# A change to a kernel

A Trainium2 kernel in Tile for eight cores. Each change is traced through the code before it is run; then its result is given, and at the end why.

## The inputs

From the reference program:

~~~python
D_MODEL = 1024
BATCH = 1
SEQ = 128
DEPTH = 2
DEC_BATCH = 1
DEC_SEQ = 256
PAST_LEN = 128
GRID_W = 64
N_MIXERS = 2
N_CONV_LAYERS = (DEPTH + 1) // 2
N_MLA_LAYERS = DEPTH // 2
N_MOD = 6
CONV_WIDTH = 31
CONV_PAD = CONV_WIDTH // 2
N_HEADS = 16
QK_NOPE_DIM = 128
ROPE_DIM = 64
QK_HEAD_DIM = QK_NOPE_DIM + ROPE_DIM
V_HEAD_DIM = 128
Q_LORA_RANK = 512
KV_LORA_RANK = 256
AXIS_ROPE_DIM = ROPE_DIM // 2
ROPE_BASE = 10000.0
Q_BLOCK = 128
D_FF = 2816
N_EXPERTS = 8
TOP_K = 2
D_FF_EXPERT = 1536
EPS = 1e-6
F32 = jnp.float32
kernel_name = 'hybrid_conv_mla_diffusion_step'
_drawn_inputs = setup_float32
def setup_float32(seed: int = 0) -> dict:
    key = jax.random.key(0)
    ks = iter(jax.random.split(key, 48))
    D = D_MODEL
    NC = N_CONV_LAYERS
    NM = N_MLA_LAYERS
    def w(shape, fan_in, mult=1.0):
        return jax.random.normal(next(ks), shape, F32) * (mult * fan_in ** -0.5)
    def gain(shape):
        return 1.0 + 0.1 * jax.random.normal(next(ks), shape, F32)
    def bias(shape):
        return 0.02 * jax.random.normal(next(ks), shape, F32)
    def nrm(shape):
        return jax.random.normal(next(ks), shape, F32)
    return {
        'x_prompt': nrm((BATCH, SEQ, D)),
        'x_sample': nrm((DEC_BATCH, DEC_SEQ, D)),
        'c': nrm((DEC_BATCH, D)),
        'cache_ckv': nrm((DEC_BATCH, NM, PAST_LEN, KV_LORA_RANK)),
        'cache_krope': nrm((DEC_BATCH, NM, PAST_LEN, ROPE_DIM)),
        'c_ctx': nrm((D,)),
        'ada_w': w((DEPTH, D, N_MOD * D), D, 0.5),
        'ada_b': bias((DEPTH, N_MOD * D)),
        'norm1_g': gain((DEPTH, D)),
        'norm2_g': gain((DEPTH, D)),
        'conv_pw1': w((NC, D, 2 * D), D),
        'conv_dw': w((NC, CONV_WIDTH, D), CONV_WIDTH),
        'conv_dw_b': bias((NC, D)),
        'conv_ln_g': gain((NC, D)),
        'conv_ln_b': bias((NC, D)),
        'conv_pw2': w((NC, D, D), D),
        'ffn_w1': w((NC, D, D_FF), D),
        'ffn_w3': w((NC, D, D_FF), D),
        'ffn_w2': w((NC, D_FF, D), D_FF),
        'mla_wdq': w((NM, D, Q_LORA_RANK), D),
        'mla_q_norm_g': gain((NM, Q_LORA_RANK)),
        'mla_wuq': w((NM, Q_LORA_RANK, N_HEADS * QK_HEAD_DIM), Q_LORA_RANK),
        'mla_wdkv': w((NM, D, KV_LORA_RANK + ROPE_DIM), D),
        'mla_kv_norm_g': gain((NM, KV_LORA_RANK)),
        'mla_wukv': w((NM, KV_LORA_RANK, N_HEADS * (QK_NOPE_DIM + V_HEAD_DIM)), KV_LORA_RANK),
        'mla_q_qk_g': gain((NM, QK_HEAD_DIM)),
        'mla_k_qk_g': gain((NM, QK_HEAD_DIM)),
        'mla_wo': w((NM, N_HEADS * V_HEAD_DIM, D), N_HEADS * V_HEAD_DIM),
        'moe_router': w((NM, D, N_EXPERTS), D),
        'moe_w1': w((NM, N_EXPERTS, D, D_FF_EXPERT), D),
        'moe_w3': w((NM, N_EXPERTS, D, D_FF_EXPERT), D),
        'moe_w2': w((NM, N_EXPERTS, D_FF_EXPERT, D), D_FF_EXPERT),
    }
def setup_float32(seed=0):
    import zlib
    import numpy as np
    out = dict(_drawn_inputs(seed))
    spreads = {}
    factors = {'cache_ckv': 3.126,
     'cache_krope': 4.005,
     'conv_dw_b': 3.602,
     'conv_ln_b': 5.497,
     'mla_q_norm_g': 5.183,
     'mla_q_qk_g': 4.236,
     'mla_k_qk_g': 7.446}
    for name, (base, spread) in spreads.items():
        noise = np.random.default_rng([zlib.crc32(name.encode()), seed]).standard_normal(out[name].shape)
        drawn = base * np.exp(spread * noise) if base else spread * noise
        out[name] = __import__('jax').numpy.asarray(drawn.astype(out[name].dtype))
    for name, factor in factors.items():
        out[name] = (out[name] * factor).astype(out[name].dtype)
    return out
def setup_inputs():
    return {k: jnp.asarray(v).astype(jnp.bfloat16) for k, v in setup_float32(0).items()}
~~~

## The kernel

This version passes the check below. Parts that the changes do not touch are left out, as marked.

~~~python
import numpy as np
import concourse.bass as bass
import concourse.tile as tile
from concourse import mybir
A = mybir.AluOpType
AF = mybir.ActivationFunctionType
AX = mybir.AxisListType
BF = mybir.dt.bfloat16
FH = mybir.dt.float16
F32 = mybir.dt.float32
F32R = mybir.dt.float32r
I32 = mybir.dt.int32
U32 = mybir.dt.uint32
RG = [list(range(8))]
ALL = ("core_a", "core_b", "hbm")
EPS = 1e-6
MAGIC = float(0x5F3759DF)
def input_shard_spec():
    return {
        "c": (None, ALL),
        "c_ctx": (ALL,),
        "ada_w": (None, ALL, None),
# ... lines 23 to 34 left out
def _consts():
# ... lines 36 to 45 left out
    C = np.ones((64, 384), np.float32)
    S = np.zeros((64, 384), np.float32)
# ... lines 48 to 55 left out
    C = np.concatenate([C, C], 0)
    S = np.concatenate([S, S], 0)
# ... lines 58 to 70 left out
def kernel(tc: tile.TileContext, ins: dict, outs: list) -> None:
    nc = tc.nc
    V, S, G, T = nc.vector, nc.scalar, nc.gpsimd, nc.tensor
# ... lines 74 to 78 left out
    def dep(inst, after):
        if after is not None:
            tc.add_manual_dep(inst.ins, after.ins.name,
                              mybir.DependencyInfo(mybir.DependencyClass.Sync, mybir.DependencyReason.DATA),
                              reason="gate")
        return inst
    with tc.sbuf_pool(name="w", bufs=1) as wp, tc.sbuf_pool(name="act", bufs=1) as ap, \
            tc.psum_pool(name="psa", bufs=4) as pa, tc.psum_pool(name="psb", bufs=2) as pb, \
            tc.psum_pool(name="pst", bufs=2) as pt:
        def big(name, shape, dt=BF):
            half = shape[1] * (shape[2] if len(shape) > 3 else 1) * shape[-1] <= 1536
            return ap.tile(shape, dt, name=name, tag="bigh" if half else "big6", bufs=4 if half else 2)
        def mmp(name, shape=(128, 384), dt=F32):
            return pa.tile(list(shape), dt, name=name, tag="mm")
        def stp(name, shape=(128, 48), dt=F32):
            return pb.tile(list(shape), dt, name=name, tag="st")
        def tpp(name, shape, dt=BF):
            return pt.tile(list(shape), dt, name=name, tag="tp")
        def hdt(name, dt=BF):
            return ap.tile([128, 512], dt, name=name, tag="hd", bufs=12)
        def xch(pairs, pat, kind="repeat"):
            with tc.collective(replica_groups=RG, shared_outs=[d for d, _ in pairs], sems=len(pairs)) as cc:
                incs = [cc.remote_dma_broadcast_einops(d, s_, remote_sem=r, **{kind: pat})
                        for (d, s_), r in zip(pairs, cc.sems)]
                for (d, _), r, inc in zip(pairs, cc.sems, incs):
                    cc.wait_inc(r, inc, acquire=[d])
        def ag(dst, src, pat):
            with tc.collective(replica_groups=RG, shared_outs=[dst], sems=1) as cc:
                (r,) = cc.sems
                inc = cc.remote_dma_broadcast_einops(dst, src, remote_sem=r, repeat=pat)
                cc.wait_inc(r, inc, acquire=[dst])
        def a2a(dst, src, pat="R p S f -> S p R f"):
            with tc.collective(replica_groups=RG, shared_outs=[dst], sems=1) as cc:
                (r,) = cc.sems
                inc = cc.remote_dma_broadcast_einops(dst, src, remote_sem=r, rearrange=pat)
                cc.wait_inc(r, inc, acquire=[dst])
        def bc(ap_, n):
            return ap_.unsqueeze(2).broadcast_to([ap_.shape[0], ap_.shape[1], n])
        def bmid(ap_, n):
            return ap_.unsqueeze(1).broadcast_to([ap_.shape[0], n, ap_.shape[1]])
        ident = wp.tile([128, 128], BF, name="ident")
        cond = wp.tile([128, 2], BF, name="cond")
        nc.sync.dma_start(out=cond[:, 0:1], in_=ins["c_ctx"][:].unsqueeze(1))
        nc.sync.dma_start(out=cond[:, 1:2], in_=ins["c"][0, :].unsqueeze(1))
        adapw = wp.tile([128, 4096], BF, name="adapw", tag="sh_f")
        ada0 = adapw[:, 0:2048]
        pw1 = adapw[:, 2048:4096].rearrange("p (k n) -> p k n", k=8)
        nc.sync.dma_start(out=ada0, in_=ins["ada_w"][0, :, 0:2048])
        nc.sync.dma_start(out=ident[:], in_=cid_d[:, :])
        v2 = wp.tile([128, 128], BF, name="v2")
# ... lines 129 to 134 left out
        v1 = wp.tile([128, 128], BF, name="v1")
# ... lines 136 to 138 left out
        v3 = wp.tile([32, 128], BF, name="v3")
        row = lambda t, k: ins[t][0, :].rearrange("(m p) -> m p", p=128)
        def const(name, val, rows=128, shape=(128, 128)):
            t = wp.tile(list(shape), BF, name=name)
            V.memset(t[:], val)
            return t
        dmy = wp.tile([128, 4], F32, name="dmy")
        V.memset(dmy[:], 1.0)
        epsb = wp.tile([128, 2], F32, name="epsb")
# ... lines 148 to 150 left out
        u = wp.tile([128, 432], BF, name="u")
# ... lines 152 to 160 left out
        identh = wp.tile([128, 128], FH, name="identh")
        V.tensor_copy(identh[:], ident[:])
        def warm(n, src=None, after=None):
            ps = stp("warm", (128, 512))
            src = wrm[:, 0:512] if src is None else src
            cols = src.free_size()
            for _ in range(n):
                dep(T.matmul(ps[:, 0:cols], lhsT=wrm[0:src.shape[0], 0:128], rhs=src, start=True, stop=True), after)
        def table(fn, src):
            if fn == AF.Abs_reciprocal_sqrt:
                S.activation(dmy[0:src.shape[0], 0:1], src, fn, scale=0.0, bias=dmy[0:src.shape[0], 1:2])
            else:
                S.activation(dmy[0:src.shape[0], 0:1], src, fn, scale=0.0)
        ARS = AF.Abs_reciprocal_sqrt
        def rsq_act(out, v, scale, eps=0):
            return S.activation(out, v, ARS, bias=epsb[0:v.shape[0], eps:eps + 1], scale=scale)
        def rsqrt(name, v, n, eng=V):
            y = ap.tile([128, n], F32, name="ry" + name, tag="ry", bufs=2)
            t = ap.tile([128, n], F32, name="rt" + name, tag="rt", bufs=2)
            eng.tensor_scalar(y[:].bitcast(I32), v.bitcast(I32), -0.5, MAGIC, A.mult, A.add)
            for _ in range(2):
                eng.tensor_tensor(t[:], y[:], y[:], A.mult)
                eng.scalar_tensor_tensor(t[:], t[:], -0.5, v, A.mult, A.mult)
                eng.scalar_tensor_tensor(y[:], t[:], 1.5, y[:], A.add, A.mult)
            return y
        table(AF.Tanh, dmy[:, 1:2])
        th = wp.tile([128, 2], F32, name="cth")
        S.activation(th[:], cond[:], AF.Tanh, scale=0.5)
        cs = wp.tile([128, 2], BF, name="cs")
        V.scalar_tensor_tensor(th[:], th[:], 1.0, cond[:], A.add, A.mult)
        V.tensor_scalar(cs[:], th[:], 0.5, None, A.mult)
        table(ARS, th[:, 0:1])
        warm(6)
        pse = stp("pse", (128, 16, 2))
        for m in range(16):
            T.matmul(pse[:, m, :], lhsT=ada0[:, 128 * m:128 * m + 128], rhs=cs[:], start=True, stop=True)
        pe = wp.tile([128, 32], F32, name="pe")
        pe_i = V.tensor_copy(pe[:], pse[:].rearrange("p m c -> p (m c)"))
        me8 = wp.tile([128, 8, 32], F32, name="me8")
        ag(me8[:], pe[:], "R p f -> S p R f")
        vT = wp.tile([128, 3, 128], F32, name="vT")
# ... lines 202 to 206 left out
        dwh = wp.tile([128, 31], F32, name="dwh")
        V.tensor_scalar(dwh[:], dwT, 0.5, None, A.mult)
        diag = wp.tile([128, 31, 128], BF, name="diag", tag="sh_c")
        def mkdiag(eng, k):
            return eng.tensor_scalar(diag[:, k, :], ident[:], dwT[:, k:k + 1], 0.5, A.mult, A.mult)
        ss = wp.tile([128, 3], F32, name="ss")
        junk = ap.tile([128, 1024], BF, name="junk", tag="xt")
        junk2 = wp.tile([128, 1024], BF, name="junk2", tag="sh_e")
# ... lines 215 to 218 left out
        dep(nc.sync.dma_start(out=pw1[:, :, 128:256], in_=pw1v[:, :, bass.ds(pid * 128 + 1024, 128)]), pe_i)
        rx = wp.tile([128, 3], F32, name="rx")
        rsq_act(rx[:], ss[:], 1.0 / 1024)
        table(AF.Tanh, rx[:, 0:1])
        dgx = wp.tile([128, 3, 128], FH, name="dgx")
        for t in range(3):
            V.tensor_scalar(dgx[:, t, :], ident[:], rx[:, t:t + 1], None, A.mult)
        dep(nc.sync.dma_start(out=pw1[:, :, 0:128], in_=pw1v[:, :, bass.ds(pid * 128, 128)]), pe_i)
# ... lines 227 to 232 left out
        for t in range(3):
            warm(3 if t < 2 else 2, xn[:, t, 0:512])
        mode = wp.tile([128, 16, 2], F32, name="mode")
        red = V.tensor_reduce(mode[:], me8[:].rearrange("p r (m c) -> p m c r", c=2), AX.X, A.add)
        V.tensor_tensor(mode[:], mode[:], bc(adab[:, 0:16], 2), A.add)
        g1e = wp.tile([128, 8, 2], F32, name="g1e")
        V.scalar_tensor_tensor(g1e[:], mode[:, 8:16, :], 1.0, bc(n1g(0), 2), A.add, A.mult)
        pw2t = [wp.tile([128, 4, 1024], BF, name="pw2%d" % i, tag=("sh_b", "sh_a1")[i]) for i in range(2)]
        pw2v = ins["conv_pw2"][0, :, :].rearrange("(k p) n -> p k n", p=128)
        adaLa = wp.tile([128, 4096], BF, name="adaLa", tag="sh_a0")
        dep(nc.gpsimd.dma_start(out=v3[4:12, :], in_=row("conv_ln_g", 8)), red)
        dep(nc.gpsimd.dma_start(out=v3[12:20, :], in_=row("conv_ln_b", 8)), red)
        dep(nc.gpsimd.dma_start(out=v3[20:24, :], in_=row("mla_q_norm_g", 4)), red)
        dep(nc.gpsimd.dma_start(out=v3[24:26, :], in_=row("mla_kv_norm_g", 2)), red)
        for i, nm_ in enumerate(("mla_q_qk_g", "mla_k_qk_g")):
            dep(nc.gpsimd.dma_start(out=v3[2 + i:3 + i, :], in_=ins[nm_][:, 0:128]), red)
            dep(nc.gpsimd.dma_start(out=v3[i:i + 1, 0:64], in_=ins[nm_][:, 128:192]), red)
        xo = wp.tile([48, 1024], BF, name="xo")
        dep(nc.sync.dma_start(out=xo[0:16, :], in_=ins["x_prompt"][0, bass.ds(pid * 16, 16), :]), red)
        for t in range(2):
            dep(nc.sync.dma_start(out=xo[16 + 16 * t:32 + 16 * t, :], in_=ins["x_sample"][0, bass.ds(pid * 16 + 128 * t, 16), :]), red)
        ropeO = wp.tile([128, 2, 32], BF, name="ropeO")
        dep(nc.sync.dma_start(out=ropeO[:].rearrange("p a b -> p (a b)"), in_=own_d[bass.ds(pid * 128, 128), :]), red)
        cck = wp.tile([128, 320], BF, name="cck")
        dep(nc.sync.dma_start(out=cck[:, 0:256], in_=ins["cache_ckv"][0, 0, :, :]), red)
        dep(nc.sync.dma_start(out=cck[:, 256:320], in_=ins["cache_krope"][0, 0, :, :]), red)
        rw = wp.tile([128, 8, 8], BF, name="rw")
        dep(nc.sync.dma_start(out=rw[:], in_=ins["moe_router"][0, :, :].rearrange("(k p) e -> p k e", p=128)), red)
        dep(nc.sync.dma_start(out=adaLa[:], in_=ins["ada_w"][0, :, 2048:6144]), red)
        for q in range(4):
            dep(nc.sync.dma_start(out=pw2t[q // 2][:, 2 * (q % 2):2 * (q % 2) + 2, :], in_=pw2v[:, 2 * q:2 * q + 2, :]), red)
        kc = wp.tile([128, 128 + 768 + 8 + 128], BF, name="kc")
        perm = kc[:, 0:128]
        ropeC = kc[:, 128:512]
        ropeS = kc[:, 512:896]
        hmask = kc[:, 896:904]
        tri = kc[:, 904:1032]
        adaLr = [adaLa]
        adaL = lambda m: adaLa[:, 128 * m:128 * m + 128] if m < 32 else adaLr[1][:, 128 * m - 4096:128 * m - 3968]
        hT = big("hT", [128, 8, 384], FH)
        psg = mmp("psg")
        psa_ = mmp("psa_")
        def xtr(k):
            t_ = (tpp, stp, mmp)[k % 3]("xtp", (128, 384), F32)
            for t in range(3):
                T.matmul(t_[:, 128 * t:128 * t + 128], lhsT=xn[:, t, 128 * k:128 * k + 128], rhs=dgx[:, t, :], start=True, stop=True)
            for c, (lo, hi) in enumerate(((0, 128), (128, 384))):
                if (c == 0) != (k in (2, 5)):
                    S.activation(hT[:, k, lo:hi], t_[:, lo:hi], AF.Identity, bias=mode[:, k, c:c + 1], scale=g1e[:, k, c:c + 1])
                else:
                    V.tensor_scalar(hT[:, k, lo:hi], t_[:, lo:hi], g1e[:, k, c:c + 1], mode[:, k, c:c + 1], A.mult, A.add)
        def pwm(k):
            T.matmul(psg[:], lhsT=pw1[:, k, 128:256], rhs=hT[:, k, :], start=(k == 0), stop=(k == 7))
            T.matmul(psa_[:], lhsT=pw1[:, k, 0:128], rhs=hT[:, k, :], start=(k == 0), stop=(k == 7))
        for k in range(8):
            xtr(k)
            if k >= 2:
                pwm(k - 2)
        for k in range(0, 18):
            mkdiag(G, k)
        pwm(6)
        pwm(7)
        sg = ap.tile([128, 384], F32, name="sg", tag="f15", bufs=7)
        S.activation(sg[:], psg[:], AF.Tanh, scale=0.5)
        table(ARS, sg[:, 0:1])
        V.scalar_tensor_tensor(u[:, 15:143], sg[:, 0:128], 1.0, psa_[:, 0:128], A.add, A.mult)
        u_i = V.scalar_tensor_tensor(u[:, 158:414], sg[:, 128:384], 1.0, psa_[:, 128:384], A.add, A.mult)
        NPE = 24
        for k in range(18, NPE):
            dep(mkdiag(V, k), u_i)
        acc = ap.tile([128, 400], F32, name="acc", tag="xt")
        for k in range(NPE, 31):
            uk = u[:, k:k + 399]
            if k == NPE:
                V.tensor_scalar(acc[:, 0:399], uk, dwh[:, k:k + 1], dwb, A.mult, A.add)
            else:
                dv_i = V.scalar_tensor_tensor(acc[:, 0:399], uk, dwh[:, k:k + 1], acc[:, 0:399], A.mult, A.add)
        psc = mmp("psc", (128, 400))
        for k in range(NPE):
            cv_i = T.matmul(psc[:, 0:399], lhsT=diag[:, k, :], rhs=u[:, k:k + 399], start=(k == 0), stop=(k == NPE - 1))
        cu = wp.tile([128, 8, 48], BF, name="cu")
        V.tensor_tensor(cu[:, :, 0:16], psc[:, 0:128].rearrange("p (r j) -> p r j", r=8),
# ... lines 315 to 319 left out
        rwf = wp.tile([128, 8, 8], F32, name="rwf")
        G.tensor_copy(rwf[:], rw[:])
        U = wp.tile([128, 8, 48], BF, name="U")
        def late(nm, m0, n, after=None):
            psl = pb.tile([128, n, 2], F32, name="psl" + nm, tag="st")
            for m in range(n):
                dep(T.matmul(psl[:, m, :], lhsT=adaL(m0 + m), rhs=cs[:], start=True, stop=True), after)
            pl = wp.tile([128, 2 * n], F32, name="pl" + nm)
            ml8 = wp.tile([128, 8, 2 * n], F32, name="ml8" + nm, tag="ml8")
            ml = wp.tile([128, n, 2], F32, name="modl" + nm)
            return psl, pl, ml8, ml
        def late_copy(psl, pl, after):
            return dep(V.tensor_copy(pl[:], psl[:].rearrange("p m c -> p (m c)")), after)
        a2a(U[:], cu[:])
        warm(3, cu[:].rearrange("p r j -> p (r j)"))
        pslA, plA, ml8A, mlA = late("a", 0, 32, cu_i)
        x0 = wp.tile([128, 8, 48], F32, name="x0", tag="xres", bufs=2)
# ... lines 337 to 341 left out
        for k in range(8):
            mm0 = T.matmul(psm[:], lhsT=onesD[:], rhs=U[:, k, :], start=(k == 0), stop=(k == 7))
        tp = tpp("vtp", (128, 32))
        dep(T.transpose(tp[:], v3[:], ident[0:32, 0:32]), mm0)
        S.copy(vT[:, 2, 0:32], tp[:])
        lng = vT[:, 2, 4:12]
        lnb = vT[:, 2, 12:20]
        gqk = wp.tile([128, 1], F32, name="gqk")
# ... lines 350 to 352 left out
        qkng = vT[:, 2, 20:26]
        late_copy(pslA, plA, mm0)
        ag(ml8A[:], plA[:], "R p f -> S p R f")
        warm(5, None, mm0)
        fw13 = wp.tile([128, 2, 8, 352], BF, name="fw13", tag="sh_d")
        fw1, fw3 = fw13[:, 0], fw13[:, 1]
        fw2 = wp.tile([128, 3, 1024], BF, name="fw2", tag="sh_e")
        dep(nc.sync.dma_start(out=fw1, in_=ins["ffn_w1"][0, :, :].rearrange("(k p) n -> p k n", p=128)), mm0)
        dep(nc.sync.dma_start(out=kc[:], in_=call_d[:, :]), mm0)
        wdkv = wp.tile([128, 8, 320], BF, name="wdkv")
        mean = ap.tile([128, 48], F32, name="mean")
        S.copy(mean[:], psm[:])
        xc = ap.tile([128, 8, 48], F32, name="xc", tag="f15", bufs=7)
        xc_i = V.tensor_tensor(xc[:], U[:], bmid(mean[:], 8), A.subtract)
        sq = ap.tile([128, 8, 48], BF, name="sq", tag="sq", bufs=2)
        S.activation(sq[:], xc[:], AF.Square)
        psv = stp("psv")
        for k in range(8):
            T.matmul(psv[:], lhsT=onesD[:], rhs=sq[:, k, :], start=(k == 0), stop=(k == 7))
        warm(3, sq[:].rearrange("p k j -> p (k j)"))
        xg = ap.tile([128, 8, 48], F32, name="xg", tag="f15", bufs=7)
        xg_i = G.tensor_tensor(xg[:], xc[:], bc(lng, 48), A.mult)
        rs = ap.tile([128, 48], F32, name="rsln", tag="rs", bufs=2)
        rsq_act(rs[:], psv[:], 1.0)
        table(AF.Tanh, rs[:, 0:1])
        xg1_i = V.tensor_tensor(xg[:], xg[:], bmid(rs[:], 8), A.mult)
        warm(4, None, xg1_i)
        dep(nc.sync.dma_start(out=fw3, in_=ins["ffn_w3"][0, :, :].rearrange("(k p) n -> p k n", p=128)), xg1_i)
        dep(nc.sync.dma_start(out=fw2[:, 0:2, :], in_=ins["ffn_w2"][0, 0:256, :].rearrange("(k p) n -> p k n", p=128)), xg1_i)
        dep(nc.sync.dma_start(out=fw2[0:96, 2, :], in_=ins["ffn_w2"][0, 256:352, :]), xg1_i)
        dep(nc.sync.dma_start(out=wdkv[:], in_=ins["mla_wdkv"][0, :, :].rearrange("(k p) n -> p k n", p=128)), xg1_i)
        xg2_i = V.tensor_tensor(xg[:], xg[:], bc(lnb, 48), A.add)
        dep(V.tensor_reduce(mlA[:], ml8A[:].rearrange("p r (m c) -> p m c r", c=2), AX.X, A.add), xg2_i)
        tl = ap.tile([128, 8, 48], F32, name="tl", tag="f15", bufs=7)
        warm(2, None, xg2_i)
        tl_i = S.activation(tl[:], xg[:], AF.Tanh, scale=0.5)
        table(ARS, tl[:, 0, 0:1])
        su = ap.tile([128, 8, 48], FH, name="su")
        su_i = V.scalar_tensor_tensor(su[:], tl[:], 1.0, xg[:], A.add, A.mult)
        def expand(name, src, eng=G, after=None):
            e = wp.tile([128, 8, 48], BF, name=name)
            f = eng.copy if eng is S else eng.tensor_copy
            dep(f(e[:, :, 0:16], bc(src[:, :, 0], 16)), after)
            dep(f(e[:, :, 16:48], bc(src[:, :, 1], 32)), after)
            return e
        def small(name, src, g=None, mul=None):
            s = wp.tile([128, 8, 2], F32, name=name)
            if g is not None:
                V.scalar_tensor_tensor(s[:], src, 1.0, bc(g, 2), A.add, A.mult)
            else:
                V.tensor_scalar(s[:], src, mul, None, A.mult)
            return s
# ... lines 405 to 410 left out
        for m in range(8):
            for k in range(8):
                T.matmul(pso[:, m, :], lhsT=pw2t[k // 4][:, k % 4, 128 * m:128 * m + 128], rhs=su[:, k, :],
                         start=(k == 0), stop=(k == 7))
        def residual(name, ps, gate, xin, dt=F32):
            x = wp.tile([128, 8, 48], F32, name=name, tag="xres", bufs=2)
            t = ap.tile([128, 8, 48], F32, name="rt_" + name, tag="f15", bufs=7)
            sq = ap.tile([128, 8, 48], BF, name="sq" + name, tag="sq", bufs=2)
            for hf in range(2):
                s_ = slice(4 * hf, 4 * hf + 4)
                r_i = V.tensor_tensor(t[:, s_, :], ps[:, s_, :], gate[:, s_, :], A.mult)
                if hf == 0:
                    warm(3, None, r_i)
                V.tensor_tensor(x[:, s_, :], t[:, s_, :], xin[:, s_, :], A.add)
                S.activation(sq[:, s_, :], x[:, s_, :], AF.Square)
            sqs[name] = sq
            return x
        sqs = {}
        def rms_mod(name, xname, x, eG, eS, dts, wn=0, nxt=None):
            sq = sqs[xname]
            ps = stp("rms" + name)
            for k in range(8):
                T.matmul(ps[:], lhsT=onesD[:], rhs=sq[:, k, :], start=(k == 0), stop=(k == 7))
            if wn:
                warm(wn, sq[:].rearrange("p k j -> p (k j)"))
            xg = ap.tile([128, 8, 48], F32, name="xg" + name, tag="f15", bufs=7)
            V.tensor_tensor(xg[:], x[:], eG[:], A.mult)
            rs = ap.tile([128, 48], F32, name="rs" + name, tag="rs", bufs=2)
            rsq_act(rs[:], ps[:], 1.0)
            if nxt is not None:
                table(nxt, rs[:, 0:1])
            res = [ap.tile([128, 8, 48], dt, name="h%d" % i + name, tag="h%d" % i, bufs=1) for i, dt in enumerate(dts)]
            for hf in range(2):
                s_ = slice(4 * hf, 4 * hf + 4)
                V.tensor_tensor(xg[:, s_, :], xg[:, s_, :], bmid(rs[:], 4), A.mult)
                V.tensor_tensor(res[0][:, s_, :], xg[:, s_, :], eS[:, s_, :], A.add)
            for h in res[1:]:
                V.tensor_tensor(h[:], xg[:], eS[:], A.add)
            return res
        def agh(nm, src):
            hs = [big(nm + str(i), [128, 8, 4, 48], FH) for i in range(2)]
            xch([(hs[i][:].rearrange("p r k j -> p r (k j)"),
                  src[:, 4 * i:4 * i + 4, :].rearrange("p k j -> p (k j)")) for i in range(2)], "R p f -> S p R f")
            return lambda k: hs[k // 4][:, :, k % 4, :].rearrange("p r (t j) -> p t r j", t=3)
# ... lines 455 to 457 left out
        def ffn(Hin, w1s, w3s, mts, tag, first=None, nxt=None):
            hid = []
            for (lo, n) in mts:
# ... lines 461 to 468 left out
                t1 = ap.tile([128, 384], F32, name="t1" + tag, tag="f15", bufs=7)
                S.activation(t1[0:n, :], pA[0:n, :], AF.Tanh, scale=0.5)
                t2 = ap.tile([128, 384], F32, name="t2" + tag, tag="f15", bufs=7)
# ... lines 472 to 478 left out
        def rowout(name, nk, w2s, hids, evac=None, wn=0, mid=None):
            P = [big(name + str(i), [128, 8, 4, 48]) for i in range(2)]
# ... lines 481 to 494 left out
        def exsum(name, P, wn=0, mid=None):
            R = [big("R" + name + str(i), [128, 8, 4, 48]) for i in range(2)]
# ... lines 497 to 500 left out
            if wn:
                warm(wn, P[1][:, :, 3, :])
            ps = mmp("sum" + name, (128, 8, 48))
            for hf in range(2):
                for r in range(8):
                    last = T.matmul(ps[:, 4 * hf:4 * hf + 4, :].rearrange("p k j -> p (k j)"), lhsT=ident[:],
                                    rhs=R[hf][:, r, :, :].rearrange("p k j -> p (k j)"), start=(r == 0), stop=(r == 7))
            return ps, last
        po_last = {}
        MT = [(0, 128), (128, 128), (256, 96)]
        g_ffn = []
        warm(7, h2[:].rearrange("p k j -> p (k j)"))
        hid = ffn(Hf, lambda k, lo, n: fw1[:, k, lo:lo + n], lambda k, lo, n: fw3[:, k, lo:lo + n], MT, "f", g_ffn, ARS)
        adaLb = wp.tile([128, 6144], BF, name="adaLb", tag="sh_a1")
        adaLr.append(adaLb)
        g0 = g_ffn[0]
        wkrd = ap.tile([128, 8, 2, 64], BF, name="wkrd", tag="xt")
        for i in range(2):
            dep(G.tensor_copy(wkrd[:, :, i, :], wdkv[:, :, 256:320]), g0)
        dep(nc.sync.dma_start(out=adaLb[:, 0:3072], in_=ins["ada_w"][1, :, 0:3072]), g0)
        dep(nc.sync.dma_start(out=adaLb[:, 3072:6144], in_=ins["ada_w"][1, :, 3072:6144]), g0)
        wdq = wp.tile([128, 8, 512], BF, name="wdq", tag="sh_f")
        wdqv = ins["mla_wdq"][0, :, :].rearrange("(k p) n -> p k n", p=128)
        dep(nc.sync.dma_start(out=wdq[:, 0:4, :], in_=wdqv[:, 0:4, :]), g0)
        dep(nc.sync.dma_start(out=wdq[:, 4:8, :], in_=wdqv[:, 4:8, :]), g0)
        wukv = wp.tile([128, 2, 512], BF, name="wukv")
        wuq = wp.tile([128, 4, 384], BF, name="wuq")
        wo = wp.tile([128, 2, 1024], BF, name="wo")
        dep(nc.sync.dma_start(out=wukv[:], in_=ins["mla_wukv"][0, :, :].rearrange("(k p) n -> p k n", p=128)), g0)
        dep(nc.sync.dma_start(out=wuq[:], in_=ins["mla_wuq"][0, :, :].rearrange("(k p) n -> p k n", p=128)), g0)
        wqrd = wp.tile([128, 4, 2, 64], BF, name="wqrd")
        ksz = lambda i: 96 if i == 2 else 128
        pslB, plB, ml8B, _ = late("b", 32, 16)
        V.tensor_copy(plB[:], pslB[:].rearrange("p m c -> p (m c)"))
        ag(ml8B[:], plB[:], "R p f -> S p R f")
        mlB = wp.tile([128, 48, 2], F32, name="modlb")
        def modred(ml8, lo, hi, after=None):
            dep(V.tensor_reduce(mlB[:, lo:hi, :], ml8[:].rearrange("p r (m c) -> p m c r", c=2), AX.X, A.add), after)
            V.tensor_tensor(mlB[:, lo:hi, :], mlB[:, lo:hi, :], bc(adab[:, 48 + lo:48 + hi], 2), A.add)
        modred(ml8B, 0, 16)
# ... lines 541 to 543 left out
        ml8C = wp.tile([128, 8, 64], F32, name="ml8c", tag="ml8")
        plC = wp.tile([128, 64], F32, name="plc")
        def mods1():
            psl = stp("pslc", (128, 32, 2))
            for m in range(32):
                dep(T.matmul(psl[:, m, :], lhsT=adaL(48 + m), rhs=cs[:], start=True, stop=True), po_last["F"])
            V.tensor_copy(plC[:], psl[:].rearrange("p m c -> p (m c)"))
        psx, lastf = rowout("F", 3, lambda i, m: fw2[0:ksz(i), i, 128 * m:128 * m + 128],
                            lambda i: hid[i][0:ksz(i), 0:384], wn=2, mid=mods1)
        ag(ml8C[:], plC[:], "R p f -> S p R f")
        x2 = residual("x2", psx[:], eg2_0, x1)
        dep(nc.sync.dma_start(out=wo[:], in_=ins["mla_wo"][0, :, :].rearrange("(k p) n -> p k n", p=128)), lastf)
        moew = {}
        for nm, tags in (("moe_w1", ("sh_d", "sh_c")), ("moe_w3", ("sh_e", "sh_b"))):
            moew[nm] = [wp.tile([128, 4, 1536], BF, name=nm + str(hf), tag=tags[hf]) for hf in range(2)]
        def moe_load(nm, q, gate):
            v = ins[nm][0, 0, :, :].rearrange("(k p) n -> p k n", p=128)
            dep(nc.sync.dma_start(out=moew[nm][q // 2][:, 2 * (q % 2):2 * (q % 2) + 2, :], in_=v[:, 2 * q:2 * q + 2, :]), gate)
        moe_load("moe_w1", 0, lastf)
        moe_load("moe_w1", 1, lastf)
        (h3,) = rms_mod("b", "x2", x2, eG1_1, eS1_1, [FH], 6)
        psq = mmp("psq", (128, 7, 48))
        for m in (4, 5, 6, 0, 1, 2, 3):
            for k in range(8):
                if m < 4:
                    lh = wdq[:, k, 128 * m:128 * m + 128]
                elif m < 6:
                    lh = wdkv[:, k, 128 * (m - 4):128 * (m - 4) + 128]
                else:
                    lh = wkrd[:, k, :, :].rearrange("p a b -> p (a b)")
                T.matmul(psq[:, m, :], lhsT=lh, rhs=h3[:, k, :], start=(k == 0), stop=(k == 7))
        sqc = ap.tile([128, 6, 48], BF, name="sqc")
# ... lines 576 to 581 left out
        krg = ap.tile([128, 48], FH, name="krg")
# ... lines 583 to 585 left out
        rq = ap.tile([128, 2, 48], F32, name="rq")
        rsq_act(rq[:], psr[:], 1.0)
        cqr = ap.tile([128, 6, 48], F32, name="cqr")
        V.tensor_tensor(cqr[:], psq[:, 0:6, :], bc(qkng, 48), A.mult)
        CS = ap.tile([128, 8, 48], FH, name="CS")
        V.tensor_tensor(CS[:, 4:6, :], cqr[:, 4:6, :], bmid(rq[:, 1, :], 2), A.mult)
        S.copy(CS[:, 6, :], psq[:, 6, :])
        kt1 = ap.tile([128, 48], F32, name="kt1")
        kt2 = ap.tile([128, 48], F32, name="kt2")
# ... lines 595 to 597 left out
        V.tensor_tensor(CS[:, 7, 16:48], kt1[:, 0:32], kt2[:, 0:32], A.add)
        cs_i = V.tensor_tensor(CS[:, 0:4, :], cqr[:, 0:4, :], bmid(rq[:, 0, :], 4), A.mult)
        Cq, Ck = [big(n_, [128, 8, 4, 48], FH) for n_ in ("Cq", "Ck")]
        xch([(d[:].rearrange("p r k j -> p r (k j)"), CS[:, lo:lo + 4, :].rearrange("p k j -> p (k j)"))
# ... lines 602 to 604 left out
        ccT = wp.tile([128, 3, 128], BF, name="ccT")
        tp = tpp("cctp", (128, 3, 128))
        for i in range(2):
            dep(T.transpose(tp[:, i, :], cck[:, 128 * i:128 * i + 128], ident[:]), g0)
        ckd = wp.tile([128, 2, 64], BF, name="ckd")
        dep(V.tensor_copy(ckd[:], cck[:, 256:320].unsqueeze(1).broadcast_to([128, 2, 64])), g0)
        T.transpose(tp[:, 2, :], ckd[:].rearrange("p a b -> p (a b)"), ident[:])
        V.tensor_copy(ccT[:], tp[:])
        for i in range(2):
            V.tensor_copy(wqrd[:, :, i, :], wuq[:, :, 192 * i + 128:192 * i + 192])
        KR = wp.tile([128, 512], FH, name="KR")
        V.tensor_scalar(KR[:, 384:512], ccT[:, 2, :], gkr, None, A.mult)
        sqk = [hdt("sqk%d" % i) for i in range(3)]
        kqN = wp.tile([128, 1792], FH, name="kqN", tag="sh_f")
# ... lines 619 to 621 left out
        for h in range(2):
            ps = mmp("kcp", (128, 128))
            for k in range(2):
                dep(T.matmul(ps[:], lhsT=wukv[:, k, 256 * h:256 * h + 128], rhs=ccT[:, k, :], start=(k == 0), stop=(k == 1)), pr_i)
            dep(V.tensor_copy(kN[h][:, 384:512], ps[:]), cs_i)
            dep(S.activation(sqk[h][:, 384:512], ps[:], AF.Square), cs_i)
        vS = ap.tile([128, 4, 256], FH, name="vS", tag="vS")
        def vcol(k):
            return wukv[:, k, :].rearrange("p (h x) -> p h x", h=2)[:, :, 128:256]
        psvc = mmp("psvc", (128, 2, 128))
        for k in range(2):
            dep(T.matmul(psvc[:], lhsT=ccT[:, k, :], rhs=vcol(k), start=(k == 0), stop=(k == 1)), pr_i)
        dep(V.tensor_copy(vS[:, 3, :], psvc[:].rearrange("p h x -> p (h x)")), cs_i)
        warm(8, CS[:].rearrange("p k j -> p (k j)"))
        sl = [slice(0, 128), slice(128, 256), slice(256, 384), slice(384, 512)]
        Cv = lambda k: (Cq if k < 4 else Ck)[:, :, k % 4, :].rearrange("p r (t j) -> p t r j", t=3)
        def mm2(ps, lh, k0, nk):
            for k in range(nk):
                i = T.matmul(ps[:], lhsT=lh(k), rhs=Cv(k0 + k), start=(k == 0), stop=(k == nk - 1))
            return i
        g_att = None
        Cr = ap.tile([128, 3, 384], FH, name="Cr")
# ... lines 644 to 649 left out
        for h in range(2):
            i = mm2(psk[h], lambda k: wukv[:, k, 256 * h:256 * h + 128], 4, 2)
            g_att = g_att or i
            S.activation(sqk[h][:, 0:384], psk[h][:], AF.Square)
# ... lines 654 to 656 left out
        qrg = ap.tile([128, 384], FH, name="qrg", tag="f15", bufs=7)
# ... lines 658 to 661 left out
        qt1 = ap.tile([128, 384], F32, name="qt1", tag="f15", bufs=7)
        qt2 = ap.tile([128, 384], F32, name="qt2", tag="f15", bufs=7)
# ... lines 664 to 666 left out
        for h in range(2):
            ps = mmp("qp")
            mm2(ps, lambda k: wuq[:, k, 192 * h:192 * h + 128], 0, 4)
            S.activation(sqq[h][:, 0:384], ps[:], AF.Square)
            psqn.append(ps)
        V.tensor_tensor(qt2[:], psw[:], ropeS, A.mult)
        qR_i = V.tensor_tensor(qR[:, 0:384], qt1[:], qt2[:], A.add)
        for h in range(2):
            qN_i = dep(V.tensor_scalar(qN[h], psqn[h][:], gqk[:], None, A.mult), qR_i)
        for q in range(2, 4):
            moe_load("moe_w1", q, g_att)
        for q in range(4):
            moe_load("moe_w3", q, g_att)
        mw2t = [wp.tile([128, 6, 1024], BF, name="mw2" + str(i), tag="sh_a" + str(i)) for i in range(2)]
        mw2v = ins["moe_w2"][0, 0, :, :].rearrange("(k p) n -> p k n", p=128)
        rkB = ap.tile([128, 2, 512], F32, name="rkB")
# ... lines 683 to 693 left out
        rqs = ap.tile([128, 6], F32, name="rqs")
# ... lines 695 to 700 left out
        io = wp.tile([48, 8], F32, name="io")
        G.iota(io[:], [[1, 8]], 0, 0, allow_small_or_imprecise_dtypes=True)
        iot = wp.tile([128, 256], BF, name="iot")
        G.iota(iot[:], [[1, 256]], 1, 0, allow_small_or_imprecise_dtypes=True)
        O = ap.tile([128, 2, 8, 48], FH, name="O")
        qh = [(qt, h) for qt in range(3) for h in range(2)]
        pps, mxs, nn = [], [], []
        for qt, h in qh:
# ... lines 709 to 717 left out
            sc = ap.tile([128, 384], F32, name="sc", tag="f15", bufs=7)
            mx = ap.tile([128, 4], F32, name="mx", tag="mx", bufs=6)
# ... lines 720 to 727 left out
        for t in range(3):
# ... lines 729 to 731 left out
            dep(V.tensor_copy(vS[:, t, :], ps[:].rearrange("p h x -> p (h x)")), qN_i if t < 2 else mx_i)
        warm(7, None, sc_i)
        pSs, dqs = [], []
        for i_, (qt, h) in enumerate(qh):
            mx = mxs[i_]
            V.reciprocal(mx[:, 3:4], mx[:, 2:3])
            dq = ap.tile([128, 128], FH, name="dq", tag="dq", bufs=6)
            dq_i = V.tensor_scalar(dq[:], ident[:], mx[:, 3:4], None, A.mult)
            dqs.append(dq)
        for i_, (qt, h) in enumerate(qh):
# ... lines 742 to 750 left out
            pSs.append(pS)
        warm(4, None, pT_i)
        table(ARS, pS[:, 0:1])
        for i_, (qt, h) in enumerate(qh):
# ... lines 755 to 762 left out
        S2r = ap.tile([48, 1024], FH, name="S2r", tag="vS")
        for hf in range(2):
            tp = tpp("s2tp", (48, 4, 128))
            for k in range(4):
                dep(T.transpose(tp[:, k, :], eS2_1[:, 4 * hf + k, :], ident[:]), po_last["W"])
            (S.copy if hf else V.tensor_copy)(S2r[:, 512 * hf:512 * hf + 512], tp[:].rearrange("p k d -> p (k d)"))
        psB = stp("psB", (48, 8))
        for k in range(8):
            dep(T.matmul(psB[:], lhsT=eS2_1[:, k, :], rhs=rw[:, k, :], start=(k == 0), stop=(k == 7)), po_last["W"])
        lgS = ap.tile([48, 8], F32, name="lgS")
        V.tensor_copy(lgS[:], psB[:])
        x3 = residual("x3", psx3[:], eg1_1, x2)
        sq = sqs["x3"]
        psc_ = stp("rms4", (48, 1))
        for k in range(8):
            T.matmul(psc_[:], lhsT=sq[:, k, :], rhs=onesD[:, 0:1], start=(k == 0), stop=(k == 7))
        xg = ap.tile([128, 8, 48], F32, name="xg4", tag="f15", bufs=7)
        xgh = ap.tile([128, 8, 48], FH, name="xgh", tag="h0")
        psl_ = mmp("pslg", (48, 8))
        tph = [tpp("tph", (48, 4, 128), FH) for _ in range(2)]
        for hf in range(2):
            s_ = slice(4 * hf, 4 * hf + 4)
            V.tensor_tensor(xg[:, s_, :], x3[:, s_, :], eG2_1[:, s_, :], A.mult)
            S.copy(xgh[:, s_, :], xg[:, s_, :])
        rs = ap.tile([48, 1], F32, name="rs4")
        rsq_act(rs[:], psc_[:], 1.0)
        table(AF.Exp, rs[:, 0:1])
        for hf in range(2):
            for k in range(4 * hf, 4 * hf + 4):
                T.matmul(psl_[:], lhsT=xg[:, k, :], rhs=rwf[:, k, :], start=(k == 0), stop=(k == 7))
            for k in range(4):
                tlast = T.transpose(tph[hf][:, k, :], xgh[:, 4 * hf + k, :], identh[:])
        h4t = ap.tile([48, 1024], FH, name="h4t", tag="xt")
        def h4half(hf):
            c_ = slice(512 * hf, 512 * hf + 512)
            return V.scalar_tensor_tensor(h4t[:, c_], tph[hf][:].rearrange("p k d -> p (k d)"), rs[:, 0:1], S2r[:, c_], A.mult, A.add)
        h4half(0)
        lg = ap.tile([48, 8], F32, name="lg")
        V.scalar_tensor_tensor(lg[:], psl_[:], rs[:, 0:1], lgS[:], A.mult, A.add)
        m8 = ap.tile([48, 8], F32, name="m8")
        V.max(m8[:], lg[:])
        nm = ap.tile([48, 4], F32, name="nm")
        nm_i = V.tensor_scalar(nm[:, 0:1], m8[:, 0:1], -1.0, None, A.mult)
        ex = ap.tile([48, 8], F32, name="ex")
        S.activation(nm[:, 1:2], m8[:, 1:2], AF.Exp, bias=nm[:, 0:1])
        ex_i = S.activation(ex[:], lg[:], AF.Exp, bias=nm[:, 0:1])
        i8 = ap.tile([48, 8], U32, name="i8")
        V.max_index(i8[:], m8[:], lg[:])
        dep(h4half(1), nm_i)
        i8f = ap.tile([48, 2], F32, name="i8f")
        V.tensor_copy(i8f[:], i8[:, 0:2])
        mk = ap.tile([48, 8], F32, name="mk")
# ... lines 815 to 820 left out
        gt = ap.tile([128, 3], F32, name="gt")
# ... lines 822 to 830 left out
        table(AF.Tanh, gt[:, 0:1])
        warm(8, None, tlast)
        warm(4, xk[:, 0, 0:512])
        mm_ = ap.tile([128, 4], BF, name="mm_")
# ... lines 835 to 840 left out
        cnt = ap.tile([1, 1], I32, name="cnt")
        V.tensor_copy(cnt[:], pp4[0:1, 3:4])
        g_xk = T.matmul(stp("gx", (1, 128))[:], lhsT=xk[:, 0, 1023:1024], rhs=wrm[:, 0:128], start=True, stop=True)
        for c in range(3):
            tp = tpp("otp", (128, 128), FH)
            dep(T.transpose(tp[:], Cr[:, c, 0:128], identh[:]), tlast)
            oc = ap.tile([128, 128], BF, name="oc", tag="oc", bufs=3)
# ... lines 848 to 852 left out
        posm = ap.tile([128, 3], F32, name="posm")
# ... lines 854 to 856 left out
        sel = ap.tile([128, 3, 256], BF, name="sel", tag="sel")
        selg = ap.tile([128, 3, 256], FH, name="selg", tag="selg")
# ... lines 859 to 866 left out
        MP = [big("M%d" % i, [128, 8, 4, 48]) for i in range(2)]
# ... lines 868 to 871 left out
        def sparse(CAP):
# ... lines 873 to 881 left out
            for i in range(12):
# ... lines 883 to 886 left out
                t1 = ap.tile([128, CAP], F32, name="mt1", tag="f15", bufs=7)
                S.activation(t1[:], ps[:, 0, :], AF.Tanh, scale=0.5)
                t2 = ap.tile([128, CAP], F32, name="mt2", tag="f15", bufs=7)
# ... lines 890 to 896 left out
            for ci, (c0, cn) in enumerate(cts):
# ... lines 898 to 900 left out
                st = ap.tile([128, 384], FH, name="selT%d" % ci, tag="selT%d" % ci)
# ... lines 902 to 906 left out
            if c1:
                y1t = ap.tile([128, 2, 512], BF, name="y1t", tag="vS")
                if c1 < 128:
                    G.memset(y1t[:], 0.0)
                ydt = ap.tile([128, 8, c1], BF, name="ydt", tag="xt")
# ... lines 912 to 917 left out
            def ytok(half):
                ps = mmp("yt", (128, 512))
                for i in range(12):
                    T.matmul(ps[:], lhsT=hs[i][:, 0:128], rhs=mW2(i, 512 * half, 512), start=(i == 0), stop=(i == 11))
                y = ap.tile([128, 512], BF, name="yS", tag="yS0", bufs=2)
                V.tensor_copy(y[:, 0:256], ps[:, 0:256])
                S.copy(y[:, 256:512], ps[:, 256:512])
                ys[half][0] = y
# ... lines 926 to 941 left out
        PAD = 24
        def dense():
            gB = ap.tile([128, 384], F32, name="gB", tag="f15", bufs=7)
            ps = mmp("gB")
            for t in range(3):
                dg = ap.tile([128, 128], FH, name="dgg", tag="dq", bufs=6)
# ... lines 948 to 950 left out
            HF = big("HF", [128, 8, 384], FH)
# ... lines 952 to 963 left out
        def choose(caps):
            if len(caps) == 1:
                sparse(caps[0]) if caps[0] else dense()
                return
            h = len(caps) // 2
            with tc.If(n_tok <= caps[h - 1]) as cmp:
                choose(caps[:h])
            with cmp.Else():
                choose(caps[h:])
        choose([176, 256, 0])
        xalls = wp.tile([128, 24, 128], BF, name="xalls", tag="sh_b")
        RM = [big("RM%d" % i, [128, 8, 4, 48]) for i in range(2)]
# ... lines 976 to 981 left out
        def esum(i):
# ... lines 983 to 990 left out
            t = ap.tile([128, 4, 48], F32, name="rt4", tag="rt4", bufs=2)
            V.tensor_tensor(t[:, 0:nk, :], psy[:], eg2_1[:, s_, :], A.mult)
            xb = ap.tile([128, 4, 48], BF, name="xb", tag="xb", bufs=3)
# ... lines 994 to 996 left out
        def etrans(i):
            hf, lo, hi = pieces[i]
            nk = hi - lo
            tpo = tpp("tpo", (48, nk, 128))
            for k in range(nk):
                i_ = dep(T.transpose(tpo[:, k, :], xbs[i][:, k, :], ident[:]), prev)
            xt = ap.tile([48, 128 * nk], BF, name="xtk", tag="xtk%d" % lo)
            (V.tensor_copy if lo == 4 else S.copy)(xt[:], tpo[:].rearrange("p k d -> p (k d)"))
            xts.append(xt)
            return i_
# ... lines 1007 to 1019 left out
~~~

## The check

Each version is built for the chip and then run in the instruction-level simulator with its race detector on. The run must end, and the outputs must be finite and agree with the reference within bounds. A version can fail by a data race, a semaphore race, a deadlock, NaN or inf, wrong values, a read of memory that it has not written, or a refusal by the build. The simulator fills memory that was never written with NaN and refuses most reads of bytes that still belong to an earlier tile. Tile gives a tile its slot at its first write; tiles of one tag take their slots in the order in which the code first writes them, while other ready work may be reordered; a deadlock over slots is found when the kernel is built.

## Change 1, to the kernel above

~~~diff
--- before.py
+++ after.py
@@ -247,6 +247,7 @@
         for i, nm_ in enumerate(("mla_q_qk_g", "mla_k_qk_g")):
             dep(nc.gpsimd.dma_start(out=v3[2 + i:3 + i, :], in_=ins[nm_][:, 0:128]), red)
             dep(nc.gpsimd.dma_start(out=v3[i:i + 1, 0:64], in_=ins[nm_][:, 128:192]), red)
+        dep(nc.sync.dma_start(out=adaLa[:], in_=ins["ada_w"][0, :, 2048:6144]), red)
         xo = wp.tile([48, 1024], BF, name="xo")
         dep(nc.sync.dma_start(out=xo[0:16, :], in_=ins["x_prompt"][0, bass.ds(pid * 16, 16), :]), red)
         for t in range(2):
@@ -258,9 +259,10 @@
         dep(nc.sync.dma_start(out=cck[:, 256:320], in_=ins["cache_krope"][0, 0, :, :]), red)
         rw = wp.tile([128, 8, 8], BF, name="rw")
         dep(nc.sync.dma_start(out=rw[:], in_=ins["moe_router"][0, :, :].rearrange("(k p) e -> p k e", p=128)), red)
-        dep(nc.sync.dma_start(out=adaLa[:], in_=ins["ada_w"][0, :, 2048:6144]), red)
-        for q in range(4):
-            dep(nc.sync.dma_start(out=pw2t[q // 2][:, 2 * (q % 2):2 * (q % 2) + 2, :], in_=pw2v[:, 2 * q:2 * q + 2, :]), red)
+        def pw2_load(q, after):
+            dep(nc.sync.dma_start(out=pw2t[q // 2][:, 2 * (q % 2):2 * (q % 2) + 2, :], in_=pw2v[:, 2 * q:2 * q + 2, :]), after)
+        for q in range(3):
+            pw2_load(q, red)
         kc = wp.tile([128, 128 + 768 + 8 + 128], BF, name="kc")
         perm = kc[:, 0:128]
         ropeC = kc[:, 128:512]
@@ -281,25 +283,30 @@
                     S.activation(hT[:, k, lo:hi], t_[:, lo:hi], AF.Identity, bias=mode[:, k, c:c + 1], scale=g1e[:, k, c:c + 1])
                 else:
                     V.tensor_scalar(hT[:, k, lo:hi], t_[:, lo:hi], g1e[:, k, c:c + 1], mode[:, k, c:c + 1], A.mult, A.add)
-        def pwm(k):
+        def pwg(k):
             T.matmul(psg[:], lhsT=pw1[:, k, 128:256], rhs=hT[:, k, :], start=(k == 0), stop=(k == 7))
+        def pwa(k):
             T.matmul(psa_[:], lhsT=pw1[:, k, 0:128], rhs=hT[:, k, :], start=(k == 0), stop=(k == 7))
         for k in range(8):
             xtr(k)
             if k >= 2:
-                pwm(k - 2)
-        for k in range(0, 18):
+                pwg(k - 2)
+            if k >= 5:
+                pwa(k - 5)
+        for k in range(0, 22):
             mkdiag(G, k)
-        pwm(6)
-        pwm(7)
+        pwa(3)
+        pwg(6)
+        pwa(4)
+        pwg(7)
+        for k in (5, 6, 7):
+            pwa(k)
         sg = ap.tile([128, 384], F32, name="sg", tag="f15", bufs=7)
         S.activation(sg[:], psg[:], AF.Tanh, scale=0.5)
         table(ARS, sg[:, 0:1])
         V.scalar_tensor_tensor(u[:, 15:143], sg[:, 0:128], 1.0, psa_[:, 0:128], A.add, A.mult)
         u_i = V.scalar_tensor_tensor(u[:, 158:414], sg[:, 128:384], 1.0, psa_[:, 128:384], A.add, A.mult)
-        NPE = 24
-        for k in range(18, NPE):
-            dep(mkdiag(V, k), u_i)
+        NPE = 22
         acc = ap.tile([128, 400], F32, name="acc", tag="xt")
         for k in range(NPE, 31):
             uk = u[:, k:k + 399]
@@ -353,10 +360,11 @@
         qkng = vT[:, 2, 20:26]
         late_copy(pslA, plA, mm0)
         ag(ml8A[:], plA[:], "R p f -> S p R f")
-        warm(5, None, mm0)
+        warm(2, None, mm0)
         fw13 = wp.tile([128, 2, 8, 352], BF, name="fw13", tag="sh_d")
         fw1, fw3 = fw13[:, 0], fw13[:, 1]
         fw2 = wp.tile([128, 3, 1024], BF, name="fw2", tag="sh_e")
+        pw2_load(3, mm0)
         dep(nc.sync.dma_start(out=fw1, in_=ins["ffn_w1"][0, :, :].rearrange("(k p) n -> p k n", p=128)), mm0)
         dep(nc.sync.dma_start(out=kc[:], in_=call_d[:, :]), mm0)
         wdkv = wp.tile([128, 8, 320], BF, name="wdkv")
@@ -369,7 +377,7 @@
         psv = stp("psv")
         for k in range(8):
             T.matmul(psv[:], lhsT=onesD[:], rhs=sq[:, k, :], start=(k == 0), stop=(k == 7))
-        warm(3, sq[:].rearrange("p k j -> p (k j)"))
+        warm(4, sq[:].rearrange("p k j -> p (k j)"))
         xg = ap.tile([128, 8, 48], F32, name="xg", tag="f15", bufs=7)
         xg_i = G.tensor_tensor(xg[:], xc[:], bc(lng, 48), A.mult)
         rs = ap.tile([128, 48], F32, name="rsln", tag="rs", bufs=2)
@@ -380,7 +388,6 @@
         dep(nc.sync.dma_start(out=fw3, in_=ins["ffn_w3"][0, :, :].rearrange("(k p) n -> p k n", p=128)), xg1_i)
         dep(nc.sync.dma_start(out=fw2[:, 0:2, :], in_=ins["ffn_w2"][0, 0:256, :].rearrange("(k p) n -> p k n", p=128)), xg1_i)
         dep(nc.sync.dma_start(out=fw2[0:96, 2, :], in_=ins["ffn_w2"][0, 256:352, :]), xg1_i)
-        dep(nc.sync.dma_start(out=wdkv[:], in_=ins["mla_wdkv"][0, :, :].rearrange("(k p) n -> p k n", p=128)), xg1_i)
         xg2_i = V.tensor_tensor(xg[:], xg[:], bc(lnb, 48), A.add)
         dep(V.tensor_reduce(mlA[:], ml8A[:].rearrange("p r (m c) -> p m c r", c=2), AX.X, A.add), xg2_i)
         tl = ap.tile([128, 8, 48], F32, name="tl", tag="f15", bufs=7)
@@ -442,8 +449,10 @@
             res = [ap.tile([128, 8, 48], dt, name="h%d" % i + name, tag="h%d" % i, bufs=1) for i, dt in enumerate(dts)]
             for hf in range(2):
                 s_ = slice(4 * hf, 4 * hf + 4)
-                V.tensor_tensor(xg[:, s_, :], xg[:, s_, :], bmid(rs[:], 4), A.mult)
-                V.tensor_tensor(res[0][:, s_, :], xg[:, s_, :], eS[:, s_, :], A.add)
+                g_i = V.tensor_tensor(xg[:, s_, :], xg[:, s_, :], bmid(rs[:], 4), A.mult)
+                if hf:
+                    dep(g_i, h_i)
+                h_i = V.tensor_tensor(res[0][:, s_, :], xg[:, s_, :], eS[:, s_, :], A.add)
             for h in res[1:]:
                 V.tensor_tensor(h[:], xg[:], eS[:], A.add)
             return res
@@ -518,16 +527,15 @@
         for i in range(2):
             dep(G.tensor_copy(wkrd[:, :, i, :], wdkv[:, :, 256:320]), g0)
         dep(nc.sync.dma_start(out=adaLb[:, 0:3072], in_=ins["ada_w"][1, :, 0:3072]), g0)
-        dep(nc.sync.dma_start(out=adaLb[:, 3072:6144], in_=ins["ada_w"][1, :, 3072:6144]), g0)
+        dep(nc.sync.dma_start(out=wdkv[:], in_=ins["mla_wdkv"][0, :, :].rearrange("(k p) n -> p k n", p=128)), g0)
         wdq = wp.tile([128, 8, 512], BF, name="wdq", tag="sh_f")
         wdqv = ins["mla_wdq"][0, :, :].rearrange("(k p) n -> p k n", p=128)
         dep(nc.sync.dma_start(out=wdq[:, 0:4, :], in_=wdqv[:, 0:4, :]), g0)
         dep(nc.sync.dma_start(out=wdq[:, 4:8, :], in_=wdqv[:, 4:8, :]), g0)
+        dep(nc.sync.dma_start(out=adaLb[:, 3072:6144], in_=ins["ada_w"][1, :, 3072:6144]), g0)
         wukv = wp.tile([128, 2, 512], BF, name="wukv")
         wuq = wp.tile([128, 4, 384], BF, name="wuq")
         wo = wp.tile([128, 2, 1024], BF, name="wo")
-        dep(nc.sync.dma_start(out=wukv[:], in_=ins["mla_wukv"][0, :, :].rearrange("(k p) n -> p k n", p=128)), g0)
-        dep(nc.sync.dma_start(out=wuq[:], in_=ins["mla_wuq"][0, :, :].rearrange("(k p) n -> p k n", p=128)), g0)
         wqrd = wp.tile([128, 4, 2, 64], BF, name="wqrd")
         ksz = lambda i: 96 if i == 2 else 128
         pslB, plB, ml8B, _ = late("b", 32, 16)
@@ -552,6 +560,8 @@
                             lambda i: hid[i][0:ksz(i), 0:384], wn=2, mid=mods1)
         ag(ml8C[:], plC[:], "R p f -> S p R f")
         x2 = residual("x2", psx[:], eg2_0, x1)
+        dep(nc.sync.dma_start(out=wukv[:], in_=ins["mla_wukv"][0, :, :].rearrange("(k p) n -> p k n", p=128)), lastf)
+        dep(nc.sync.dma_start(out=wuq[:], in_=ins["mla_wuq"][0, :, :].rearrange("(k p) n -> p k n", p=128)), lastf)
         dep(nc.sync.dma_start(out=wo[:], in_=ins["mla_wo"][0, :, :].rearrange("(k p) n -> p k n", p=128)), lastf)
         moew = {}
         for nm, tags in (("moe_w1", ("sh_d", "sh_c")), ("moe_w3", ("sh_e", "sh_b"))):
@@ -560,7 +570,6 @@
             v = ins[nm][0, 0, :, :].rearrange("(k p) n -> p k n", p=128)
             dep(nc.sync.dma_start(out=moew[nm][q // 2][:, 2 * (q % 2):2 * (q % 2) + 2, :], in_=v[:, 2 * q:2 * q + 2, :]), gate)
         moe_load("moe_w1", 0, lastf)
-        moe_load("moe_w1", 1, lastf)
         (h3,) = rms_mod("b", "x2", x2, eG1_1, eS1_1, [FH], 6)
         psq = mmp("psq", (128, 7, 48))
         for m in (4, 5, 6, 0, 1, 2, 3):
@@ -673,7 +682,7 @@
         qR_i = V.tensor_tensor(qR[:, 0:384], qt1[:], qt2[:], A.add)
         for h in range(2):
             qN_i = dep(V.tensor_scalar(qN[h], psqn[h][:], gqk[:], None, A.mult), qR_i)
-        for q in range(2, 4):
+        for q in range(1, 4):
             moe_load("moe_w1", q, g_att)
         for q in range(4):
             moe_load("moe_w3", q, g_att)
~~~

### Trace

1. The hunks, in order.
 - adaLa load: the `ada_w` load into adaLa (tag sh_a0) moves ahead of the xo loads on the sync queue. Same bytes, same gate `red`.
 - pw2: `pw2_load(q, after)` is added; q=0..2 keep gate `red`.
 - Pointwise matmuls: `pwm` is split into `pwg` (psg) and `pwa` (psa_); the order changes. GpSimd builds diag 0..21 instead of 0..17, the V loop for 18..23 goes, and NPE becomes 22.
 - warm(5) becomes warm(2); `pw2_load(3, mm0)` is added; warm(3) becomes warm(4).
 - The wdkv load gated by xg1_i is removed.
 - rms_mod: a `dep` from h_i of half 0 to the multiply of half 1.
 - After ffn: a wdkv load gated by g0 is inserted after the first adaLb load; the second adaLb load goes after wdq; the wukv and wuq loads go.
 - After x2: wukv and wuq loads return, gated by lastf.
 - `moe_load("moe_w1", 1, lastf)` goes; the later loop becomes range(1, 4).

2. adaLa. Could the earlier place precede its tile or meet another sh_a0 tile? `adaLa = wp.tile([128, 4096], BF, name="adaLa", tag="sh_a0")` stands above the moved line. The printed readers are in late("a"), m=0..31, columns 0..4095, all written by the one load of 2048:6144. mw2t[0] takes sh_a0 much later. Closed.

3. pw2. q=0 writes pw2t[0][:, 0:2], q=1 writes pw2t[0][:, 2:4], q=2 writes pw2t[1][:, 0:2], q=3 writes pw2t[1][:, 2:4]. Does q=3 still precede its reader in the code? It stands before the kc load; the reader is `lhsT=pw2t[k // 4][:, k % 4, ...]` below su. k=6 and 7 read [:, 2:4] of pw2t[1], so Tile finds the write and orders the read behind it. The first write of sh_a1 is still q=2, before adaLb. The gate mm0 is a matmul that does not need pw2, so no cycle forms. Closed.

4. Accumulation order. For k=0..7, pwg runs at k=2..7 with 0..5, and pwa runs at k=5,6,7 with 0,1,2. After the loop: pwa(3), pwg(6), pwa(4), pwg(7), pwa(5), pwa(6), pwa(7).
 - psg receives 0..7 in order, with start at 0 and stop at 7. psa_ receives 0..7 in order too.
 - Would interleaving harm the bits? psg and psa_ are separate tiles of tag mm. Each [128,384] fp32 is 1536 bytes, padded to one bank, so one group's first matmul clears a different bank, as the Trainium skill limits the clearing to the bank written.
 - hT[:, k, :] is written in xtr(k) ahead of each use; pwa(7) comes after xtr(7).
 - mm has four slots. xtr takes mm at k=2 and k=5 only, beside psg and psa_. The evacuations do not depend on pwm, so the slots can be released. Closed.

5. diag and taps. GpSimd writes diag[:, 0..21, :] from ident and dwT, all SBUF, and `eng.tensor_scalar` was already run on GpSimd for k=0..17. The PE loop reads k=0 (first), k=11 and k=21 (last), all written; stop falls at k=21.
 - The vector loop runs k=22..30. At k=22 the `k == NPE` branch initialises acc with dwb, then 23..30 accumulate: nine taps. 22+9=31, so no tap is lost or doubled.
 - u[:, 30:429] stays inside 432 columns. diag slices 22..30 stay unwritten, and no printed line reads them. Closed.

6. Warm counts alter only how many matmuls write a scratch stp tile. The argument of warm(4) is sq, already written. Closed.

7. rms_mod. At hf=0, `if hf:` is false and h_i is assigned; at hf=1, g_i waits for h_i of half 0. Both are on Vector in that code order, so the edge points backwards and cannot close a cycle. Closed.

8. wdkv. Who writes these bytes before the first read? The tile is declared near kc: `wdkv = wp.tile([128, 8, 320], BF, name="wdkv")`, with its own default tag. Its only printed writer was the removed line gated by xg1_i. The new writer stands below:
 - `dep(G.tensor_copy(wkrd[:, :, i, :], wdkv[:, :, 256:320]), g0)` for i=0, 1;
 - then the adaLb load of 0:3072;
 - then `dep(nc.sync.dma_start(out=wdkv[:], ...), g0)`.
 
 Both copies therefore come before the load in the code.

9. Could the shared gate g0 make the load precede the copies? The copies and the load each depend on g0, and nothing makes the copies depend on the load. Tile derives dependencies from the access history in code order: the copy sees no earlier write of wdkv, and the later load becomes a write after read that must follow the copies. The scheduler may reorder only ready work, and the load has that edge to the copies. The order is therefore fixed the wrong way round on every schedule.

10. What do the copies read? A tile gets its slot at its first write. Here the first write comes after the two reads, so wdkv[:, :, 256:320] (8 x 64 columns on 128 partitions) holds nothing the kernel wrote for that tile. There is no earlier round of the tile to inherit from, as the code is straight-line and the name is used once. Any unseen writer would have to lie in the left-out lines of ffn or around it; the sole load in the passing code covered the whole tile and was the removed one.

11. Is the value harmless? wkrd feeds psq[:, 6, :] through `lh = wkrd[:, k, :, :]` at m=6, then `S.copy(CS[:, 6, :], psq[:, 6, :])`, the rope part of the keys. NaN fill would reach the attention. The read itself comes first, at the GpSimd copy.

12. wukv and wuq. Are their readers below the new place? The printed first readers are the wqrd copies from wuq and the kcp matmuls from wukv, both far below x2. Lines 541 to 543 do not show the names in print; the printed readers are closed by the loads gated by lastf.

13. adaLb second half: late("b", 32, 16) needs m=32..47, columns 0..2047 of adaLb. mods1 needs m=48..79, columns 2048..6143. Both loads still stand above these uses. Closed.

14. moe_w1. q=1 writes moew[0][:, 2:4] at g_att, before q=2 and 3 write moew[1]; all four quarters are loaded once. sh_d was already taken by q=0 under lastf. Closed.

15. Weighing: steps 8 to 10 give one fault, certain on every schedule: the GpSimd copies read wdkv before its only write. NaN downstream is a consequence, and a refusal at the build is possible but less direct. The forecast is a read of memory never written.

Verdict before the run: it reads memory that it has not written, or goes out of bounds (chance of passing: 3 in 100).

### Result

The version read memory that it had not written, or went out of bounds.

~~~text
concourse.bass_interp.WorkerFailure: Worker process crashed during simulation: 1 (exit code 1), 3 (exit code 1), 4 (exit code 1), 5 (exit code 1), 6 (exit code 1), 7 (exit code 1), 8 (exit code 1)
Worker 1 raised RuntimeError: Attempt to read data for sbuf tensor wdkv_476 (id: 58) accessed memory that's uninitialized
(The other workers' errors are in this exception's `raised`, and on stderr.)
~~~

## Trying a fix

Steps 8 to 10 found this fault: `wdkv_476` is the tile whose columns 256:320 the two `wkrd` copies read before its only load. The repair has to put that load first in code; moving the copies below it keeps the new gate `g0` and the load order.

~~~diff
--- before.py
+++ after.py
@@ -525,8 +525,8 @@
         g0 = g_ffn[0]
         wkrd = ap.tile([128, 8, 2, 64], BF, name="wkrd", tag="xt")
+        dep(nc.sync.dma_start(out=adaLb[:, 0:3072], in_=ins["ada_w"][1, :, 0:3072]), g0)
+        dep(nc.sync.dma_start(out=wdkv[:], in_=ins["mla_wdkv"][0, :, :].rearrange("(k p) n -> p k n", p=128)), g0)
         for i in range(2):
             dep(G.tensor_copy(wkrd[:, :, i, :], wdkv[:, :, 256:320]), g0)
-        dep(nc.sync.dma_start(out=adaLb[:, 0:3072], in_=ins["ada_w"][1, :, 0:3072]), g0)
-        dep(nc.sync.dma_start(out=wdkv[:], in_=ins["mla_wdkv"][0, :, :].rearrange("(k p) n -> p k n", p=128)), g0)
         wdq = wp.tile([128, 8, 512], BF, name="wdq", tag="sh_f")
         wdqv = ins["mla_wdq"][0, :, :].rearrange("(k p) n -> p k n", p=128)
~~~

The full load of `wdkv` now precedes both copies and the `psq` matmuls, so each reader waits for it. No tile or byte is added, and `wkrd` stays the next tile of tag xt after `acc`. The copies now wait for a DMA whose gate `g0` needs neither copy, so no cycle forms. What remains is a hidden reader of `wukv` or `wuq` in left-out lines, or a second fault that the stopped run hid; both look unlikely. Chance of passing: 90 in 100.

The patched version passed the check.

The pass confirms that putting the `wdkv` load above both `wkrd` copies cures the fault; the patched version was not run on a chip. It keeps the gate `g0` and the load's place behind the first `adaLb` load. It gives up only the copies' freedom to run before the load, which they never validly had. The other hunks passed together; none was tested alone.

## Why change 1 failed

The rule that decides the case is that a read must stand below its write in the code; it comes from Tile's dependency tracking, which goes by access history in code order. In the passing kernel the load gated by `xg1_i` stood far above the copies, so it was on record before them.

A chip would be harmed too: by the code, `wkrd` would be filled from whatever the slot of `wdkv` held, and the true weights would land afterwards, so `psq[:, 6, :]` would be wrong (not run on a chip).

The trace in hindsight. The forecast was right. Steps 8 to 10 decided it, and they hold. Step 10 rested in part on the left-out lines of `ffn` holding no writer of `wdkv`; the message settles that for the bytes read, since they were uninitialized at the read. Step 12 left lines 541 to 543 open; the patched version keeps `wukv` and `wuq` in the same late place and passes, which closes that doubt for the simulator. Step 11's spread of NaN was not seen, because the read stopped the run first. The patched version's pass shows no second fault behind the first.

To carry over. When a change moves a load later in a Tile kernel, check that it still stands above every read in the code that needs its bytes, small staging copies included; sharing one gate does not order the load before the copy.
